# A change to a kernel

A Trainium2 kernel in raw Bass. Each change is traced through the code before it is run; then its result is given, and at the end why.

## The inputs

From the reference program:

~~~python
D_MODEL = 1024
BATCH = 1
SEQ = 256
DEPTH = 1
CHUNK = 64
Q_BLOCK = 128
EPS = 1e-6
D_ATTN = D_MODEL // 2
HEAD_DIM = 64
N_HEADS = D_ATTN // HEAD_DIM
N_IDX_HEADS = 4
IDX_DIM = 64
TOPK_MAX = 256
D_POOL = D_MODEL // 2
POOL_WINDOWS = (2, 4, 8, 16)
N_POOL_GROUPS = len(POOL_WINDOWS)
POOL_GROUP_DIM = D_POOL // N_POOL_GROUPS
N_BRANCH = 2
N_EXPERTS = 32
TOP_K_EXPERTS = 4
D_EXPERT = D_MODEL
SWIGLU_LIMIT = 7.0
SWIGLU_ALPHA = 1.702
_WIDTHS = (D_ATTN, D_ATTN, D_ATTN, N_IDX_HEADS * IDX_DIM, IDX_DIM, N_IDX_HEADS, D_POOL, N_BRANCH * D_MODEL)
D_IN_PROJ = sum(_WIDTHS)
SPLIT_OFFSETS = tuple(int(v) for v in np.cumsum(_WIDTHS)[:-1])
kernel_name = "hybrid_dsa_pool_moe_block"
_drawn_inputs = setup_inputs
def setup_inputs(seed: int = 0) -> dict:
    key = jax.random.key(seed)
    ks = jax.random.split(key, 20)
    f32 = jnp.float32
    nrm = lambda k, shape, s: jax.random.normal(k, shape, f32) * s
    return {
        "x": nrm(ks[0], (BATCH, SEQ, D_MODEL), 1.0),
        "attn_norm_g": 1.0 + nrm(ks[1], (DEPTH, D_MODEL), 0.05),
        "w_in": nrm(ks[2], (DEPTH, D_MODEL, D_IN_PROJ), D_MODEL ** -0.5),
        "q_norm_g": 1.0 + nrm(ks[3], (DEPTH, HEAD_DIM), 0.05),
        "k_norm_g": 1.0 + nrm(ks[4], (DEPTH, HEAD_DIM), 0.05),
        "pool_w": nrm(ks[5], (DEPTH, N_POOL_GROUPS, POOL_GROUP_DIM, POOL_GROUP_DIM), POOL_GROUP_DIM ** -0.5),
        "pool_b": nrm(ks[6], (DEPTH, D_POOL), 0.02),
        "pool_scale": 1.0 + nrm(ks[7], (DEPTH, D_POOL), 0.05),
        "w_branch_attn": nrm(ks[8], (DEPTH, D_ATTN, D_MODEL), D_ATTN ** -0.5),
        "w_branch_pool": nrm(ks[9], (DEPTH, D_POOL, D_MODEL), D_POOL ** -0.5),
        "w_out": nrm(ks[10], (DEPTH, D_MODEL, D_MODEL), D_MODEL ** -0.5),
        "ffn_norm_g": 1.0 + nrm(ks[11], (DEPTH, D_MODEL), 0.05),
        "router_w": nrm(ks[12], (DEPTH, D_MODEL, N_EXPERTS), D_MODEL ** -0.5),
        "router_b": nrm(ks[13], (DEPTH, N_EXPERTS), 0.01),
        "expert_w1": nrm(ks[14], (DEPTH, N_EXPERTS, D_MODEL, 2 * D_EXPERT), D_MODEL ** -0.5),
        "expert_b1": nrm(ks[15], (DEPTH, N_EXPERTS, 2 * D_EXPERT), 0.02),
        "expert_w2": nrm(ks[16], (DEPTH, N_EXPERTS, D_EXPERT, D_MODEL), D_EXPERT ** -0.5),
        "expert_b2": nrm(ks[17], (DEPTH, N_EXPERTS, D_MODEL), 0.02),
    }
def setup_inputs(seed=0):
    import zlib
    import numpy as np
    out = dict(_drawn_inputs(seed))
    spreads = {}
    factors = {'q_norm_g': 4.13, 'k_norm_g': 3.072, 'expert_b1': 5.503, 'expert_b2': 6.362}
    for name, (base, spread) in spreads.items():
        noise = np.random.default_rng([zlib.crc32(name.encode()), seed]).standard_normal(out[name].shape)
        drawn = base * np.exp(spread * noise) if base else spread * noise
        out[name] = __import__('jax').numpy.asarray(drawn.astype(out[name].dtype))
    for name, factor in factors.items():
        out[name] = (out[name] * factor).astype(out[name].dtype)
    return out
~~~

## The kernel

This version passes the check below. Parts that the changes do not touch are left out, as marked.

~~~python
from contextlib import ExitStack
import concourse.bass as bass
from concourse import mybir
F32 = mybir.dt.float32
I32 = mybir.dt.int32
ALU = mybir.AluOpType
ACT = mybir.ActivationFunctionType
AX_X = mybir.AxisListType.X
P = 128
BANK = 512
EPS = 1e-6
CHUNK = 64
# ... lines 13 to 22 left out
def block_kernel(nc, x, attn_norm_g, w_in, q_norm_g, k_norm_g, pool_w, pool_b, pool_scale,
                 w_branch_attn, w_branch_pool, w_out, ffn_norm_g, router_w, router_b,
                 expert_w1, expert_b1, expert_w2, expert_b2, out):
    _, T, D = x.shape
# ... lines 27 to 31 left out
    FE = expert_w2.shape[2]
# ... lines 33 to 54 left out
    CHUNK_N = 4096
    W1_ROWS, W2_ROWS = CHUNK_N // (2 * FE), CHUNK_N // D
    W1_CHUNKS, W2_CHUNKS = KD // W1_ROWS, KD // W2_ROWS
# ... lines 58 to 64 left out
    with ExitStack() as ctx:
# ... lines 66 to 110 left out
        g2_rows = work[0:KD // W1_ROWS, 4, 0:W1_ROWS * P]
# ... lines 112 to 114 left out
        bias_pick = sb("bias_pick", [P, SLOTS])
# ... lines 116 to 119 left out
        before = sb("before", [P, P])
# ... lines 121 to 167 left out
        chunk_used, half_used = sem("chunk_used"), sem("half_used")
        first_gathered, first_hT = sem("first_gathered"), sem("first_hT")
        names = """gain_in idx_late consts inv_ok ident_ok vec_row_ok vec_ps vec_ok x_ss x_rms x_inv inv_diag inv_ps inv_row xT_ps hT_dve hT_act
# ... lines 171 to 175 left out
            most_ok result_dve result_act stored bias_ok""".split()
        s = {n: sem(n) for n in names}
        dve_step, act_step, pool_step = sem("dve_step"), sem("act_step"), sem("pool_step")
        pick_ok, gathered, hTe_ok, gemm1, gate_ok, sig_ok, glu_ok = (
            sem(n) for n in "pick_ok gathered hTe_ok gemm1 gate_ok sig_ok glu_ok".split())
# ... lines 181 to 306 left out
        def w1_dram(e, c):
            rows = W1_ROWS * P
# ... lines 309 to 312 left out
        def w1_wide(e, b):
            rows = 2 * W1_ROWS * P
# ... lines 315 to 329 left out
        def gather_first(pe, tt, half, blocks=range(4)):
            for j in blocks:
                mm = pe.matmul(first_ps[half][:, j * SLOTS:(j + 1) * SLOTS], every(xs[:, tt, :], W1_ROWS, 4 * half + j), pick[:, tt, :],
                               start=(tt == 0 and j == 0), stop=(tt == TT - 1), skip_group_check=True)
            return mm
        def transpose_rows(pe, step=W1_ROWS):
# ... lines 336 to 342 left out
        def up_bias(pe, first=True):
            for q in range(4):
                dst = (ps_gate, ps_lin)[q // 2][SLOTS * (q % 2):SLOTS * (q % 2 + 1), :]
                rows = slice(E * q, E * (q + 1))
                mm = pe.matmul(dst, bias_pick[rows, :], b1_rows[rows, :], start=first, stop=not first, skip_group_check=True)
            return mm
        def up(pe, w, c, rows=range(W1_ROWS), bias_first=True):
            for a in rows:
                k = c * W1_ROWS + a
                at = (k % 4) * P + (k // 4) * SLOTS
                for q in range(4):
                    dst = (ps_gate, ps_lin)[q // 2][SLOTS * (q % 2):SLOTS * (q % 2 + 1), :]
                    col = q * BANK
                    mm = pe.matmul(dst, hTe[:, at:at + SLOTS], w[a][:, col:col + BANK],
                                   start=(k == 0 and not bias_first), stop=(k == KD - 1 and bias_first), skip_group_check=True)
            return mm
# ... lines 359 to 402 left out
        def build_bias_pick(e):
            return nc.vector.tensor_copy(bias_pick[:, :], mod_e[:, bass.ds(e, 1)].to_broadcast([P, SLOTS]))
# ... lines 405 to 411 left out
        def _(sp):
# ... lines 413 to 480 left out
            def wait_used(n):
                is_w1, e, c = chunk_of(n)
                if c == (W1_CHUNKS if is_w1 else W2_CHUNKS) - 1:
                    sp.wait_ge(gemm1 if is_w1 else gemm2, e + 1)
                else:
                    sp.wait_ge(chunk_used, (4 * e - 1 if is_w1 and e else 4 * e + (0 if is_w1 else 6)) + c + 1)
            def load_early(n):
                is_w1, e, c = chunk_of(n)
                src = w1_dram(e, c) if is_w1 else w2_dram(e, c)
                if n in HALVED:
                    sp.wait_ge(half_used, before_it(n) + 1)
# ... lines 492 to 501 left out
            def load_step(i, j):
                e = i * TURN + j
                sp.wait_ge(gemm1, e)
# ... lines 505 to 529 left out
            sp.wait_ge(gemm1, e)
# ... lines 531 to 541 left out
            sp.wait_ge(gemm1, e + 1)
# ... lines 543 to 606 left out
        def _(act):
# ... lines 608 to 624 left out
            act.dma_start(g2_rows, ffn_norm_g[0].rearrange("(c n) -> c n", n=W1_ROWS * P)).then_inc(s["vec_row_ok"], 16)
# ... lines 626 to 631 left out
            act.dma_start(rw[:, :, :].rearrange("p (c k) n -> p c (k n)", k=W1_ROWS), router_w[0].rearrange("(c p k) n -> p c (k n)", p=P, k=W1_ROWS)).then_inc(small_in, 16)
# ... lines 633 to 862 left out
        def _(dve):
# ... lines 864 to 900 left out
            build_bias_pick(0).then_inc(s["bias_ok"], 1)
# ... lines 902 to 969 left out
            nc.vector.tensor_copy(vecs[:, V_G2:V_G2 + KD].rearrange("p (c k) -> p k c", k=W1_ROWS),
                                  bank[7][:, V_G2 - V_PB:V_G2 - V_PB + KD].rearrange("p (k c) -> p k c", k=W1_ROWS)).then_inc(s["vec_ok"], 1)
# ... lines 972 to 1056 left out
            def merge(p, tt, half):
                g, first = gates[:, tt, gate_cols(p - 2, half)], gates[:, tt, gate_cols(GA, half)]
# ... lines 1059 to 1072 left out
                if p == WP:
                    chain.link(last)
                    last = nc.vector.tensor_tensor(first, first, term, ALU.add)
# ... lines 1076 to 1122 left out
                chain.link(nc.vector.tensor_tensor(rexp[:, tt, :], rexp[:, tt, :], chosen[:, tt, :], ALU.mult))
                chain.link(nc.vector.tensor_reduce(rsum[:, tt, 1:2], rexp[:, tt, :], AX_X, ALU.add))
                chain.link(nc.vector.reciprocal(rsum[:, tt, 2:3], rsum[:, tt, 1:2]))
                share = rexp[:, tt, :].rearrange("p (a e) -> p a e", a=1).to_broadcast([P, 4, E])
                nc.vector.tensor_scalar(weight[:, tt, :].rearrange("p (a e) -> p a e", a=4), share, rsum[:, tt, 2:3], None,
                                        ALU.mult).then_inc(s["weight_ok"], 1)
            def locate(tt):
                dve.wait_ge(s["place_ps"], tt + 1)
                chain.link(nc.vector.scalar_tensor_tensor(out=place[:, tt, :], in0=ps_out[:, tt * E:(tt + 1) * E], scalar=1.0,
                                                          in1=chosen[:, tt, :], op0=ALU.add, op1=ALU.mult))
                nc.vector.tensor_scalar(pick[:, tt, :], slot_id[:, 0:SLOTS], place[:, tt, 0:1], inv_x1(tt),
                                        ALU.is_equal, ALU.mult).then_inc(s["first_pick"], 1)
            add_first(1, 1, 0, 0, bank[0][:, :])
            dve.wait_ge(s["mT_sb"], 2 * TT)
            token_sums(WO)
            weight_sum(WO, 3)
            add_rest(2, 0, 0, bank[2][:, :])
            add_first(5, 2, 1, 1, bank[1][:, :])
            weight_sum(WO, 4)
            add_first(6, 3, 0, 1, bank[0][:, :])
            add_rest(3, 0, 1, bank[1][:, :])
            add_rest(7, 1, 1, bank[0][:, :])
            add_first(7, 4, 1, 0, bank[0][:, :])
            dve.wait_ge(s["groups_ps"], 1)
            nc.vector.tensor_copy(weight[:, 0, :], bank[7][:, 0:P]).then_inc(s["groups_sb"], 1)
            add_last(0, bank[3][:, 0:BANK // 2])
            choose(0)
            dve.wait_ge(s["x1T_ps"], 4)
            nc.vector.tensor_copy(x1T[:, 2, 0:2, :], bank[5][:, 0:BANK // 2].rearrange("p (k t) -> p k t", k=2)).then_inc(s["x1T_dve"], 1)
            add_last(1, bank[0][:, 0:BANK // 2])
            locate(0)
            dve.wait_ge(s["x1T_ps"], 5)
            nc.vector.tensor_copy(x1T[:, 2, 2:4, :], bank[1][:, 0:BANK // 2].rearrange("p (k t) -> p k t", k=2)).then_inc(s["x1T_dve"], 1)
            choose(1)
            locate(1)
            weigh(0)
            def rows_in(e, gain_at):
                dve.wait_ge(rowsT_ps, e + 1)
                rowsT_out(gain_at).then_inc(hTe_ok, 1)
            def by_rows(ap):
                return ap.rearrange("p (k n) -> p n k", k=KD)
            def glu(e, wide):
                dve.wait_ge(gemm1, e + 1)
                nc.vector.tensor_scalar(gate_e, ps_gate[:, :], SWIGLU_LIMIT, None, ALU.min).then_inc(gate_ok, 1)
                nc.vector.tensor_scalar(lin_e, ps_lin[:, :], SWIGLU_LIMIT, -SWIGLU_LIMIT, ALU.min, ALU.max).then_inc(lin_ok, 1)
                dve.wait_ge(gate_ok, e + 1)
                dve.wait_ge(lin_ok, 2 * e + 1)
                nc.vector.scalar_tensor_tensor(out=lin_e, in0=lin_e, scalar=1.0, in1=gate_e, op0=ALU.add,
                                               op1=ALU.mult).then_inc(lin_ok, 1)
                dve.wait_ge(lin_ok, 2 * e + 2)
                dve.wait_ge(sig_ok, e + 1)
                if wide:
                    lin, sig = (ap.rearrange("p (n k) -> p n k", k=KD) for ap in (lin_e, sig_e))
                    nc.vector.tensor_tensor(by_rows(act_e), lin, sig, ALU.mult).then_inc(glu_ok, 1)
                else:
                    nc.vector.tensor_tensor(act_e, lin_e, sig_e, ALU.mult).then_inc(glu_ok, 1)
            def glu_last():
                for h in range(2):
                    dve.wait_ge(gemm1, E)
                    nc.vector.tensor_scalar(pairs(gate_e, h), pairs(ps_gate, h), SWIGLU_LIMIT, None, ALU.min).then_inc(gate_ok, 1)
                    nc.vector.tensor_scalar(pairs(lin_e, h), pairs(ps_lin, h), SWIGLU_LIMIT, -SWIGLU_LIMIT,
                                            ALU.min, ALU.max).then_inc(lin_ok, 1)
                for h in range(2):
                    dve.wait_ge(gate_ok, E + h)
                    dve.wait_ge(lin_ok, 2 * E - 1 + h)
                    nc.vector.scalar_tensor_tensor(out=pairs(lin_e, h), in0=pairs(lin_e, h), scalar=1.0, in1=pairs(gate_e, h),
                                                   op0=ALU.add, op1=ALU.mult).then_inc(lin_ok, 1)
                    dve.wait_ge(lin_ok, 2 * E + 1 + h)
                    dve.wait_ge(sig_ok, E + h)
                    nc.vector.tensor_tensor(by_rows(act_last)[:, :, KD // 2 * h:KD // 2 * (h + 1)], pairs(lin_e, h), pairs(sig_e, h),
                                            ALU.mult).then_inc(glu_ok, 1)
            for half, (ready, done) in enumerate(((first_gathered, first_hT), (rowsT_ps, hTe_ok))):
                dve.wait_ge(ready, 1)
                gain = vecs[:, V_G2 + 4 * half:V_G2 + 4 * half + 4].rearrange("p (j a) -> p j a", a=1).to_broadcast([P, 4, SLOTS])
                nc.vector.tensor_tensor(hTe.rearrange("p (j h n) -> p j h n", j=4, h=2)[:, :, half, :],
                                        first_ps[half][:, 0:4 * SLOTS].rearrange("p (j n) -> p j n", j=4), gain, ALU.mult).then_inc(done, 1)
            build_pick(slot_id, 1).then_inc(pick_ok, 1)
            dve.wait_ge(s["place_ps"], TT + 1)
            chain.link(nc.vector.tensor_reduce(most[0:1, 0:1], ps_out[0:1, 2 * E:3 * E], AX_X, ALU.max))
            nc.vector.tensor_copy(most_i[0:1, 0:1], most[0:1, 0:1]).then_inc(s["most_ok"], 1)
            weigh(1)
            dve.wait_ge(s["weight_ok"], TT)
            build_put(slot_id, 0).then_inc(put_ok, 1)
            build_bias_pick(1).then_inc(s["bias_ok"], 1)
            def following(e, gain_at):
                build_bias_pick(e + 1).then_inc(s["bias_ok"], 1)
                rows_in(e + 1, gain_at)
            def next_put(e):
                dve.wait_ge(put_ps, e + 1)
                build_put(slot_id, e + 1).then_inc(put_ok, 1)
            def expert(e, wide, gain_at, first=False):
                glu(e, wide)
                if first:
                    rows_in(1, gain_at)
                else:
                    following(e, gain_at)
                build_pick(slot_id, e + 2).then_inc(pick_ok, 1)
                next_put(e)
            for e in range(TURN):
                expert(e, e >= W2_WIDE, V_G2, e == 0)
            with dve.Fori(0, (E - 2) // TURN - 1) as i:
                for j in range(TURN):
                    expert(i * TURN + TURN + j, True, V_G2W)
            glu(E - 2, True)
            following(E - 2, V_G2W)
            next_put(E - 2)
            glu_last()
            most_reg = dve.value_load(most_i[0:1, 0:1], min_val=0, max_val=T)
            with dve.If(most_reg > FIRST_SLOTS):
                with dve.Fori(0, PASSES) as r:
                    dve.wait_ge(acc_done, r * (2 * TT * E) + 2 * TT)
                    nc.vector.tensor_scalar(slot_id[:, :], slot_id[:, :], float(SLOTS), None, ALU.add).then_inc(f_ids, 1)
                    with dve.Fori(0, E) as e:
                        n = r * E + e
                        dve.wait_ge(f_ids, r + 1)
                        dve.wait_ge(acc_done, n * (2 * TT) + 2 * TT)
                        build_bias_pick(e)
                        build_pick(slot_id, e)
                        build_put(slot_id, e).then_inc(f_pick, 1)
                        dve.wait_ge(f_rowsT, n + 1)
                        rowsT_out().then_inc(f_hT, 1)
                        dve.wait_ge(f_g1, n + 1)
                        nc.vector.tensor_scalar(gate_e, ps_gate[:, :], SWIGLU_LIMIT, None, ALU.min).then_inc(f_gate, 1)
                        nc.vector.tensor_scalar(lin_e, ps_lin[:, :], SWIGLU_LIMIT, -SWIGLU_LIMIT, ALU.min, ALU.max).then_inc(f_lin, 1)
                        dve.wait_ge(f_gate, n + 1)
                        dve.wait_ge(f_lin, n + 1)
                        nc.vector.scalar_tensor_tensor(out=lin_e, in0=lin_e, scalar=1.0, in1=gate_e, op0=ALU.add,
                                                       op1=ALU.mult).then_inc(f_half, 1)
                        dve.wait_ge(f_half, n + 1)
                        dve.wait_ge(f_sig, n + 1)
                        nc.vector.tensor_tensor(act_e, lin_e, sig_e, ALU.mult).then_inc(f_glu, 1)
                dve.wait_ge(acc_done, 2 * TT * (PASSES * E + 1))
            for tt in range(TT):
                j, cols = 3 * tt, slice(tt * BANK, (tt + 1) * BANK)
                dve.wait_ge(acc_done, j + 1)
                nc.vector.tensor_tensor(xs[:, tt, cols], xs[:, tt, cols], acc[j][:, :], ALU.add).then_inc(s["result_dve"], 1)
        @block.tensor
        def _(pe):
            def idle_product(n):
                for _ in range(n):
                    pe.matmul(bank[7][:, 0:P], ident[:, :], ident[:, :], start=True, stop=True)
            pe.wait_ge(s["ident_ok"], 1)
            idle_product(6)
            pe.wait_ge(s["gain_in"], 16)
            pe.transpose(ps_out[:, V_G1:V_PB], gain_rows[:, :], ident[0:8, 0:8]).then_inc(s["vec_ps"], 1)
            for tt in range(TT):
                pe.wait_ge(x_in[tt], 16)
                for b in range(2):
                    for j in range(4):
                        mm = pe.transpose(bank[2 * tt + b][:, j * P:(j + 1) * P], xs[:, tt, (4 * b + j) * P:(4 * b + j + 1) * P], ident[:, :])
                    mm.then_inc(s["xT_ps"], 1)
            def index(half):
                w = block_w(B_IDX, W_IDX)
                for b in range(2):
                    for k in range(half * KD // 2, (half + 1) * KD // 2):
                        mm = pe.matmul(bank[4][:, b * T + CHUNK:(b + 1) * T], w[:, k, b * P:(b + 1) * P], hT[:, k, CHUNK:T],
                                       start=(b == 0 and k == 0), stop=(k == KD - 1), skip_group_check=True)
                if half:
                    mm.then_inc(s["idx_ps"], 1)
                for k in range(half * KD // 2, (half + 1) * KD // 2):
                    mm = pe.matmul(bank[5][0:ID + IH, 0:T], w[:, k, IH * ID:W_IDX], hT[:, k, :],
                                   start=(k == 0), stop=(k == KD - 1), skip_group_check=True)
                if half:
                    mm.then_inc(s["idx_ps"], 1)
            idle_product(3)
            pe.wait_ge(s["hT_dve"], 3)
            pe.wait_ge(*block_landed(B_IDX))
            index(0)
            pe.wait_ge(s["consts"], 1)
            pe.wait_ge(s["inv_diag"], TT)
            for tt in range(TT):
                mm = pe.matmul(bank[7][:, tt * P:(tt + 1) * P], ones[:, :], weight[:, tt, :], start=True, stop=True)
            mm.then_inc(s["inv_ps"], 1)
            pe.wait_ge(s["hT_act"], 4)
            pe.wait_ge(s["idx_late"], 16)
            index(1)
# ... lines 1299 to 1406 left out
            for a in range(W1_ROWS):
                at = V_G2 - V_PB + a * W1_CHUNKS
                mm = pe.transpose(bank[7][:, at:at + W1_CHUNKS], every(g2_rows, W1_ROWS, a), ident[0:W1_CHUNKS, 0:W1_CHUNKS])
# ... lines 1410 to 1511 left out
            def transpose_x1(tt, blocks, ps):
                for j, k in enumerate(blocks):
                    mm = pe.transpose(ps[:, j * P:(j + 1) * P], every(xs[:, tt, :], W1_ROWS, k), ident[:, :])
# ... lines 1515 to 1519 left out
                                   skip_group_check=True, tile_position=(0, E * c))
                mm.then_inc(s["groups_ps"], 1)
            def add_groups():
                pe.wait_ge(s["groups_sb"], 1)
                pe.matmul(bank[7][:, 2 * P:2 * P + E], weight[:, 0, :], mod_e[:, :], start=True, stop=True).then_inc(s["logits2_ps"], 1)
            def route(blocks):
                for k in blocks:
                    mm = pe.matmul(bank[2][:, 0:E], x1T[:, 2 + k // 4, k % 4, :], rw[:, k, :], start=(k == KD // 2), stop=(k == KD // 2 - 1))
                if k == KD // 2 - 1:
                    mm.then_inc(s["logits2_ps"], 1)
            def place_tokens(tt):
                pe.wait_ge(s["rt_ok"], tt + 1)
                for at, w in (((0, before), (E, ones), (2 * E, ones)), ((E, before),))[tt]:
                    mm = pe.matmul(ps_out[:, at:at + E], w[:, :], chosen[:, tt, :], start=(tt == 0 and at == 0),
                                   stop=True, skip_group_check=True)
                mm.then_inc(s["place_ps"], 1)
            def count_tokens():
                pe.matmul(ps_out[:, 2 * E:3 * E], ones[:, :], chosen[:, 1, :], start=False, stop=True,
                          skip_group_check=True).then_inc(s["place_ps"], 1)
            def transpose_weight():
                pe.wait_ge(s["weight_ok"], TT)
                for tt in range(TT):
                    mm = pe.transpose(ps_out[:, T + tt * P:T + (tt + 1) * P], weight[:, tt, :], ident[:, :])
                mm.then_inc(s["weight_ps"], 1)
            def add_x1(j):
                pe.matmul(acc[j][:, :], ident[:, :], xs[:, j // 2, (j % 2) * BANK:(j % 2 + 1) * BANK], start=False, stop=True,
                          skip_group_check=True)
            def start_acc():
                pe.wait_ge(s["weightT_sb"], 1)
                pe.wait_ge(b2_in, 16 * 4)
                for j in range(2 * TT):
                    rows = slice(E * j, E * (j + 1))
                    pe.matmul(acc[j][:, :], weightT[rows, (j // 2) * P:(j // 2 + 1) * P], b2_rows[rows, :],
                              start=True, stop=True, skip_group_check=True)
            pe.wait_ge(*block_landed(B_WO))
            pe.wait_ge(s["mT_sb"], 1)
            product(WO, 1)
            pe.wait_ge(s["c22_ok"], WP + 1)
            transpose_merged(3, 1, 1)
            pe.wait_ge(s["merge_ok"], 1)
            pe.wait_ge(s["mT_sb"], 2)
            transpose_merged(4, 1, 0)
            product(WO, 2)
            pe.wait_ge(*weight_summed(WO, 1))
            pe.wait_ge(s["token_sum"], 7)
            product(WO, 5)
            pe.wait_ge(s["out_read"], 1)
            pe.wait_ge(*weight_summed(WO, 2))
            product(WO, 6)
            pe.wait_ge(s["out_read"], 2)
            pe.wait_ge(s["token_sum"], 8)
            product(WO, 3)
            pe.wait_ge(s["out_read"], 3)
            pe.wait_ge(*weight_summed(WO, 3))
            product(WO, 7, 0, 2)
            pe.wait_ge(s["x1_ok"], 2)
            transpose_x1(0, range(0, 4), bank[4])
            transpose_x1(0, range(4, 8), bank[5])
            product(WO, 7, 1, 2)
            pe.wait_ge(s["rw_ok"], 1)
            pe.wait_ge(s["x1T_act"], 2)
            route_by_groups()
            pe.wait_ge(*weight_summed(WO, 4))
            product_4_out(0, bank[3][:, 0:BANK // 2])
            add_groups()
            pe.wait_ge(s["x1_ok"], 3)
            transpose_x1(1, range(4, 8), bank[4])
            pe.wait_ge(s["out_read"], 4)
            product_4_out(1, bank[0][:, 0:BANK // 2], range(0, 3))
            pe.wait_ge(s["x1_ok"], 4)
            transpose_x1(1, range(0, 2), bank[5])
            product_4_out(1, bank[0][:, 0:BANK // 2], range(3, 4))
            pe.wait_ge(s["consts"], 2 + G)
            place_tokens(0)
            pe.wait_ge(s["x1T_act"], 3)
            route(range(4, 7))
            pe.wait_ge(s["x1_ok"], 5)
            transpose_x1(1, range(2, 4), bank[1])
            route(range(7, 8))
            pe.wait_ge(s["x1T_dve"], 1)
# ... lines 1600 to 1619 stand in the diff
            def up_whole(w, c):
                return up(pe, w, c)
            def down_wide(w, c):
                return down(pe, w, c, wide=True)
            def up_first():
                pe.wait_ge(first_hT, 1)
                for c in range(W1_CHUNKS):
                    w, landed = chunk_at(0, w1_chunk(0, c))
# ... lines 1628 to 1637 stand in the diff
                    pe.wait_ge(s["bias_ok"], e + 1)
                    pe.wait_ge(actT_sb, e)
                    up_bias(pe)
                pe.wait_ge(hTe_ok, e + 1)
                for c in range(W1_CHUNKS):
                    w, landed = chunk_at(i, w1_chunk(j, c))
                    pe.wait_ge(*landed)
                    mm = up_chunk(w, c)
                    if c < W1_CHUNKS - 1:
                        mm.then_inc(chunk_used, 1)
                mm.then_inc(gemm1, 1)
            def up_last():
                pe.wait_ge(s["bias_ok"], E)
                pe.wait_ge(actT_sb, E - 1)
                up_bias(pe)
                pe.wait_ge(hTe_ok, E)
                for c in range(W1_CHUNKS):
                    w, landed = chunk_halves(w1_chunk(E - 1, c)), chunk_landed(w1_chunk(E - 1, c))
                    pe.wait_ge(*landed)
                    mm = up_whole(w, c)
                mm.then_inc(gemm1, 1)
            def down_expert(i, j, down_chunk):
                e = i * TURN + j
                pe.wait_ge(actT_sb, e + 1)
                pe.wait_ge(put_sb, e + 1)
                for c in range(W2_CHUNKS):
                    w, landed = chunk_at(i, w2_chunk(j, c))
                    pe.wait_ge(*landed)
                    mm = down_chunk(w, c)
                    if c < W2_CHUNKS - 1:
                        mm.then_inc(chunk_used, 1)
                mm.then_inc(gemm2, 1)
            def down_tail(e, c, ps, actT):
                for i, (a, b) in enumerate(TAIL[e, c]):
                    pe.wait_ge(tail_in(e, c, i), 16)
                    mm = down(pe, chunk_halves(w2_chunk(e, c)), c, range(a, b), ps, actT, True)
                return mm
            def gather_expert(e):
                pe.wait_ge(pick_ok, e)
                for tt in range(TT):
                    mm = gather(pe, tt)
                mm.then_inc(gathered, 1)
            def transpose_act_expert(e, wide):
                pe.wait_ge(glu_ok, e + 1)
                (transpose_act_wide if wide else transpose_act)(pe).then_inc(actT_ps, 1)
            def transpose_rows_expert(e, wide):
                pe.wait_ge(rows_ok, e)
                transpose_rows(pe, 2 * W1_ROWS if wide else W1_ROWS).then_inc(rowsT_ps, 1)
            def transpose_put_expert(e):
                pe.wait_ge(put_ok, e + 1)
                transpose_put(pe).then_inc(put_ps, 1)
            up_first()
            gather_expert(1)
            pe.wait_ge(s["bias_ok"], 2)
            pe.wait_ge(gate_ok, 1)
            pe.wait_ge(lin_ok, 1)
            up_bias(pe)
            transpose_rows_expert(1, False)
            transpose_put_expert(0)
            pe.wait_ge(glu_ok, 1)
            transpose_act(pe, range(4), bank[3]).then_inc(actT_ps, 1)
            def step(i, j, up_chunk, down_chunk, act_wide, rows_wide, first=False):
                e = i * TURN + j
                up_expert(i, j + 1, up_chunk, first)
                if first:
                    pe.wait_ge(put_sb, 1)
                    transpose_weight()
                gather_expert(e + 2)
                if first:
                    pe.wait_ge(actT_sb, 1)
                    start_acc()
                down_expert(i, j, down_chunk)
                transpose_act_expert(e + 1, act_wide)
                transpose_rows_expert(e + 2, rows_wide)
                pe.wait_ge(out_ok, e + 1)
                scatter(pe)
                transpose_put_expert(e + 1)
            for j in range(TURN):
                step(0, j, up_early, down_early, j + 1 >= W2_WIDE, j + 2 >= W1_WIDE, j == 0)
                if j in (1, 2):
# ... lines 1718 to 1743 left out
            with pe.If(most_reg > FIRST_SLOTS):
                with pe.Fori(0, PASSES * E) as n:
# ... lines 1746 to 1753 left out
                    up_bias(pe)
                    pe.wait_ge(f_w, n * (16 * PASS_DMAS) + 16 * PASS_DMAS)
                    for c in range(W1_CHUNKS):
                        mm = up(pe, ring_halves(c), c)
# ... lines 1758 to 1787 left out
~~~

## The check

Each version is built for the chip and then run in the instruction-level simulator with its race detector on. The run must end, and the outputs must be finite and agree with the reference within bounds. A version can fail by a data race, a semaphore race, a deadlock, NaN or inf, wrong values, a read of memory that it has not written, or a refusal by the build. The simulator fills memory that was never written with NaN and refuses most reads of bytes that still belong to an earlier tile.

## Change 1, to the kernel above

~~~diff
--- before.py
+++ after.py
@@ -1600,20 +1600,17 @@
             route(range(0, 2))
             pe.wait_ge(s["x1T_dve"], 2)
             route(range(2, 4))
-            pe.wait_ge(s["bias_ok"], 1)
-            up_bias(pe)
             pe.wait_ge(s["first_pick"], 1)
-            gather_first(pe, 0, 0, range(0, 2))
+            gather_first(pe, 0, 0)
+            gather_first(pe, 0, 1, range(0, 2))
             place_tokens(1)
-            gather_first(pe, 0, 0, range(2, 4))
-            gather_first(pe, 0, 1)
+            gather_first(pe, 0, 1, range(2, 4))
             pe.wait_ge(s["first_pick"], 2)
             gather_first(pe, 1, 0).then_inc(first_gathered, 1)
             gather_first(pe, 1, 1).then_inc(rowsT_ps, 1)
-            count_tokens()
-            def up_early(w, c):
-                up(pe, w, c, range(0, 1)).then_inc(half_used, 1)
-                return up(pe, w, c, range(1, W1_ROWS))
+            def up_early(w, c, bias_first=True):
+                up(pe, w, c, range(0, 1), bias_first).then_inc(half_used, 1)
+                return up(pe, w, c, range(1, W1_ROWS), bias_first)
             def down_early(w, c):
                 down(pe, w, c, range(0, W2_ROWS // 2)).then_inc(half_used, 1)
                 return down(pe, w, c, range(W2_ROWS // 2, W2_ROWS))
@@ -1628,10 +1625,13 @@
                     pe.wait_ge(*landed)
                     if c == 2:
                         pe.wait_ge(hTe_ok, 1)
-                    mm = up_early(w, c)
+                    mm = up_early(w, c, bias_first=False)
                     if c < W1_CHUNKS - 1:
                         mm.then_inc(chunk_used, 1)
-                mm.then_inc(gemm1, 1)
+                    if c == 1:
+                        count_tokens()
+                pe.wait_ge(s["bias_ok"], 1)
+                up_bias(pe, first=False).then_inc(gemm1, 1)
             def up_expert(i, j, up_chunk, first=False):
                 e = i * TURN + j
                 if not first:
~~~

### Trace

**Step 1. The diff, in order.**
- Hunk 1a: the wait `s["bias_ok"], 1` and `up_bias(pe)` leave the place before `gather_first`. They touch `bias_pick`, `b1_rows`, `ps_gate` and `ps_lin`.
- Hunk 1b: the `gather_first` calls are regrouped. Half 0 is issued whole, half 1 is split in two around `place_tokens(1)`. They touch `first_ps[0]`, `first_ps[1]`, `pick` and `ps_out`.
- Hunk 1c: `count_tokens()` is removed from after the gathers. It touches `ps_out[:, 2E:3E]` and `place_ps`.
- Hunk 1d: `up_early` gains `bias_first`.
- Hunk 2: `up_first` passes `bias_first=False`, runs `count_tokens()` after c = 1, then waits `bias_ok` 1 and issues `up_bias(pe, first=False)` carrying the `gemm1` increment.

**Step 2. Sizes.** D = 1024 and FE = 1024 give `W1_ROWS` = 4096/2048 = 2 and `W1_CHUNKS` = 8/2 = 4. In `up`, k = 2c + a runs 0 to 7. E = 32, and four row groups of 32 in `up_bias` fill 128 rows.

**Step 3. Are the start and stop flags of expert 0 sound?** With `bias_first=False`, `start=(k == 0 and not bias_first)` is true at c = 0, a = 0 for all four q. The destinations are the lower and upper partition halves of `ps_gate` and of `ps_lin`. The hStack of `SLOTS` rows is used twice per tensor; `bias_pick` has `SLOTS` columns and `at = (k % 4) * P + (k // 4) * SLOTS` packs two per 128, so SLOTS is 64. The Trainium skill's PSUM page says that a first matmul clears bits for its bank and only the 32-partition quadrants it writes. Rows 0 to 63 and 64 to 127 are disjoint quadrants, so no q clears another's sums. At k = 1 to 7 start is false and values add. `stop=(k == KD - 1 and bias_first)` is false, and `up_bias(first=False)` gives start false and stop true. The bias is added to the full sum, so the arithmetic is right if `bias_pick` still holds expert 0's selector.

**Step 4. Which increments reach `gemm1`?** Formerly the last `up_early` product carried it; now the last `up_bias` product does. Matmuls complete in order, so `glu(0)` with its `gemm1 >= 1` sees the complete sum. The sync queue's `gemm1` waits only fire later. The `half_used` increments stay one per chunk, and `chunk_used` still has three. Counts close.

**Step 5. Can the moved `count_tokens` stall anything?** The vector queue waits `place_ps >= TT + 1` = 3. `place_tokens(0)` and `(1)` give 2, `count_tokens` gives the third. Before that wait the vector queue does the two-way loop: `first_gathered` 1, then `first_hT`; `rowsT_ps` 1, then `hTe_ok` 1. PE enters `up_first` on `first_hT` 1, passes c = 0 and c = 1, issues `count_tokens`, then waits `hTe_ok` 1 at c = 2. That increment lies ahead of the `place_ps` wait, so there is no cycle. The final wait `bias_ok` 1 is met by `build_bias_pick(0)`, far earlier. No deadlock here.

**Step 6. Are the k reads of `hTe` covered?** c = 0, 1 give k 0 to 3, the half-0 columns, written by the `first_hT` instruction. c = 2, 3 give k 4 to 7, written under `hTe_ok` 1, which is waited at `c == 2`. Covered.

**Step 7. The regrouped gathers.** Half 1 now starts with j = 0, 1 before `place_tokens(1)`, whose `rt_ok >= 2` wait used to stand ahead of all of half 1. The j = 0 start clears the bits of `first_ps[1]`; j = 2, 3 then overwrite, and tt = 1 adds. That is sound within the bank. Whether an earlier reader of that bank was ordered only through `rt_ok` 2 depends on the left-out definition of `first_ps`, so this stays unsettled. `pick[:, 0, :]` is covered by `first_pick` 1.

**Step 8. Who writes `bias_pick`, and when, against the moved read?** The buffer is single: `bias_pick = sb("bias_pick", [P, SLOTS])`. The writes are `build_bias_pick(0)`, then on the vector queue, after `weigh(1)` and `build_put(slot_id, 0)`, the line `build_bias_pick(1).then_inc(s["bias_ok"], 1)`. Only after that comes `expert(0, ...)`, whose `glu` holds the first `dve.wait_ge(gemm1, e + 1)`.

**Step 9. What held `build_bias_pick(1)` back before the change?** `up_bias(pe)` stood ahead of `gather_first(pe, 1, 0).then_inc(first_gathered, 1)` on PE. The vector queue waits `first_gathered >= 1`, and PE matmuls start and complete in program order. Expert 0's bias read was thus over before the vector queue moved on. The later `place_ps` 3 wait also stood behind it.

**Step 10. What holds it back now?** The waits visible to the vector queue before the write are `first_gathered` 1, `rowsT_ps` 1, `place_ps` 3 and `weight_ok` 2. The first two are signalled before `up_first`. `place_ps` 3 is signalled after c = 1, in the middle of `up_first`. `weight_ok` is the vector queue's own. None follows the new `up_bias`, which stands after c = 3. `weigh` and `build_put` have bodies partly left out, but a wait there on the new `up_bias` would have to be on `gemm1` or a later PE signal. `weigh(0)` precedes the gathers' completion waits, and `weigh` cannot be waiting on that for tt = 1 in any printed line.

**Step 11. The other direction.** PE waits `bias_ok >= 1`, which value 2 also satisfies, so that wait does not keep the reader ahead of the second write. After c = 1 PE still has two chunks of products, each waiting on a landed load. The vector queue in that span does a reduce, a copy, `weigh(1)`, `build_put` and the selector write. The write can land first; then `up_bias` picks expert 1's row of `b1_rows` for expert 0. Or it overlaps the read. Either way the write and read of `bias_pick` are unordered.

**Step 12. The next `up_bias`.** After `gather_expert(1)` it waits `bias_ok` 2, `gate_ok` 1 and `lin_ok` 1, so its overwrite of the PSUM sums is ordered. For e ≥ 1, `following(e)` comes after `glu(e)`, hence after `gemm1` e + 1, and the bias read is before that. Only expert 0 is exposed.

**Step 13. Weighing.** The write-after-read on `bias_pick` exists on every schedule in the sense that no semaphore orders it, and the race detector should report it during the run. Wrong values of expert 0's bias would only be seen at the end of a run. The bank question of step 7 would be of the same kind. The forecast is a data race between `build_bias_pick(1)` on the vector queue and `up_bias(pe, first=False)` on PE.

Verdict before the run: it fails with a data race (chance of passing: 5 in 100).

### Result

The version failed with a data race.

~~~text
RaceCondition: Single-core race (core 0)
READ(bias_pick) without proper synchronization with prior op WRITE(bias_pick) which is DVE instruction #239, but this READ is only synchronized with DVE instructions through #228.
Prior Instruction I-1378 : DVE TensorCopy out=[dt.float32@bias_pick_set:[[64, 128], [1, 64]]] in=[dt.float32@mod_e_set+1:[[32, 128], [0, 64]]]  update:S[bias_ok]++1
Current Instruction I-2416 :  PE Matmult wait:S[bias_ok]>=1 out=[dt.float32@bank4_set:[[512, 64], [1, 512]]] in=[dt.float32@b1_rows_set:[[512, 32], [1, 512]], dt.float32@bias_pick_set:[[64, 32], [1, 64]]] start_tensor_calc=False stop_tensor_calc=True tile_size=(32, 64) tile_position=(0, 0) 
~~~

## Trying a fix

Steps 8 to 11 found it: DVE #239 (I-1378) is `build_bias_pick(1)`, and I-2416 is the first `up_bias(pe, first=False)` product, covered only through DVE #228. The write needs `gemm1` 1 before it; waiting in place keeps `bias_ok` 2 ahead of `glu(0)`.

~~~diff
--- before.py
+++ after.py
@@ -1204,4 +1204,5 @@
             dve.wait_ge(s["weight_ok"], TT)
             build_put(slot_id, 0).then_inc(put_ok, 1)
+            dve.wait_ge(gemm1, 1)
             build_bias_pick(1).then_inc(s["bias_ok"], 1)
             def following(e, gain_at):
~~~

The last expert 0 bias product carries `gemm1`, so its read and its `bias_ok` wait both precede the write. `glu(0)` takes the same wait next, with only the selector copy between, so no new deadlock arises and no count changes. The gathers stand earlier on PE and drew no report, which weighs against a bank fault in step 7. A later hazard in left-out lines remains possible. Chance of passing: 90 in 100.

The patched version passed the check.

The run confirms that the added wait orders the pair and that its place brings no deadlock; the patched version was not run on a chip. The patch cures the fault and keeps the whole change. It gives up the overlap of the selector copy with chunks 2 and 3, and puts that copy between the `gemm1` wait and the first operation of `glu(0)`. The regrouped gathers passed with the rest, but no run tested them alone.

## Why change 1 failed

The deciding rule, from the code and the message, is that a single buffer's next write must be ordered after its last read. In the passing kernel that order came from program order on PE: `up_bias(pe)` stood ahead of the product that increments `first_gathered`, for which the vector queue waits. A chip could be harmed too, as engines synchronise only through semaphores; expert 0 could receive expert 1's bias. That is not run.

The trace in hindsight. The forecast was right. Steps 8 to 11 decided it and hold. The message settles the pair and that the write could come first, as step 11 allowed. Step 7 left open whether regrouping the half-1 gathers overtakes an earlier reader of that bank. It rested on left-out lines; the patched version keeps that grouping and its run reported nothing, which settles nothing about a chip. Step 10 also rested partly on unprinted bodies of `weigh` and `build_put`; the message confirms that no wait there ordered the pair.

To carry over. When a read of a single-buffered operand is moved later on one engine, find which signal the next writer waits on and check that it still comes after the read. A `>=` wait on the writer's own counter does not hold back the next write.
